# A change to a kernel

A Trainium2 kernel in raw Bass. Each change is traced through the code before it is run; then its result is given, and at the end why.

## The inputs

From the reference program:

~~~python
D_MODEL = 1024
BATCH = 1
SEQ = 256
DEPTH = 2
GRID_W = 64
CTX_LEN = 256
N_EVEN = (DEPTH + 1) // 2
N_ODD = DEPTH // 2
EPS = 1e-6
ROPE_HEAD_DIM = 64
ROPE_FREQS = ROPE_HEAD_DIM // 4
ROPE_BASE = 10000.0
SC_WIDTH = D_MODEL // 2
DA_HEADS = 4
DA_HEAD_DIM = ROPE_HEAD_DIM
DA_V_DIM = 2 * DA_HEAD_DIM
DA_QK_WIDTH = DA_HEADS * 2 * DA_HEAD_DIM
DA_WIDTH = DA_HEADS * DA_V_DIM
Q_BLOCK = 128
EVEN_SPLITS = (SC_WIDTH, 2 * SC_WIDTH, 3 * SC_WIDTH, 3 * SC_WIDTH + DA_QK_WIDTH, 3 * SC_WIDTH + 2 * DA_QK_WIDTH)
EVEN_IN = 3 * SC_WIDTH + 2 * DA_QK_WIDTH + DA_WIDTH
EVEN_OUT = SC_WIDTH + DA_WIDTH
POOL_WINDOWS = (2, 4, 8, 16)
POOL_RADII = tuple(w // 2 for w in POOL_WINDOWS)
POOL_GROUPS = 4
POOL_WIDTH = D_MODEL // 2
POOL_GROUP_DIM = POOL_WIDTH // POOL_GROUPS
RET_HEADS = 4
RET_QK_DIM = ROPE_HEAD_DIM
RET_V_DIM = 2 * RET_QK_DIM
RET_QK_WIDTH = RET_HEADS * RET_QK_DIM
RET_WIDTH = RET_HEADS * RET_V_DIM
RET_CHUNK = 128
ODD_OUT = POOL_WIDTH + RET_WIDTH
CHUNK = 64
def setup_inputs(seed=0):
    out = dict(first_inputs(seed))
    for name, value in second_inputs(seed + 1).items():
        if name != "x":
            out[name + "_2"] = value
    return out
def setup_inputs(seed=0):
    import zlib
    import numpy as np
    out = dict(_drawn_inputs(seed))
    spreads = {}
    factors = {'da_q_norm': 8.0,
     'da_k_norm': 8.0,
     'da_lq1': 8.0,
     'da_lk1': 8.0,
     'da_lq2': 8.0,
     'da_lk2': 8.0,
     'da_subln_g': 5.304,
     'pool_scale': 5.709,
     'ret_gn_g': 8.0,
     'ffn_conv_b': 8.0,
     'gdn_norm_w_2': 8.0,
     'hgrn_lb_logits_2': 8.0,
     'hgrn_norm_w_2': 8.0,
     'gla_w_gk2_2': 3.185,
     'gla_b_gk_2': 8.0,
     'gla_norm_w_2': 22.282}
    for name, (base, spread) in spreads.items():
        noise = np.random.default_rng([zlib.crc32(name.encode()), seed]).standard_normal(out[name].shape)
        drawn = base * np.exp(spread * noise) if base else spread * noise
        out[name] = __import__('jax').numpy.asarray(drawn.astype(out[name].dtype))
    for name, factor in factors.items():
        out[name] = (out[name] * factor).astype(out[name].dtype)
    return out
~~~

## The kernel

This version passes the check below. Parts that the changes do not touch are left out, as marked.

~~~python
from contextlib import ExitStack
import numpy as np
import concourse.bass as bass
from concourse import mybir
ACT = mybir.ActivationFunctionType
ALU = mybir.AluOpType
AXX = mybir.AxisListType.X
F32 = mybir.dt.float32
F32R = mybir.dt.float32r
I32 = mybir.dt.int32
D = 1024
KC = 8
# ... lines 13 to 24 left out
def token(key, sem, value, when=0.0):
    return (key, sem, value, when)
# ... lines 27 to 34 left out
    for _, count in instruction.ins.outs[0].ap[1:]:
        n *= count
    return n
class Engine:
    def __init__(self, engine, sem, fixed=0.0, rate=0.0):
        self.engine = engine
        self.sem = sem
        self.fixed, self.rate = fixed, rate
        self.count = 0
        self.clock = 0.0
        self.passed = {}
    def wait(self, *tokens):
        for tok in tokens:
# ... lines 48 to 52 left out
            key, sem, value, when = tok
            self.clock = max(self.clock, when)
            if self.passed.get(key, 0) < value:
                self.engine.wait_ge(sem, value)
# ... lines 57 to 60 left out
    def done(self, instruction, half=False):
        self.count += 1
        instruction.then_inc(self.sem, 1)
# ... lines 64 to 67 left out
    def last(self):
        return token(id(self), self.sem, self.count, self.clock + HOP)
class ScalarEngine(Engine):
    def activation(self, out, src, func, **kw):
# ... lines 72 to 77 left out
        return self.engine.activation(out, src, func, **kw)
    def __call__(self, *tokens):
        self.before = self.clock
# ... lines 81 to 83 left out
    def dma_start(self, dst, src):
        return self.engine.dma_start(dst, src)
class TensorEngine(Engine):
# ... lines 87 to 89 left out
    def matmul(self, out, lhs, rhs, **kw):
        instruction = self.engine.matmul(out, lhs, rhs, **kw)
        n, m = columns_out(instruction), 1
        for _, count in instruction.ins.ins[1].ap[1:]:
# ... lines 94 to 97 left out
    def transpose(self, out, src, ident):
        self.clock += 0.11
        return self.engine.transpose(out, src, ident)
class Slot:
    def __init__(self, t, free=()):
        self.t = t
        self.free = list(free)
        self.held = False
# ... lines 106 to 108 left out
class Pair:
    def __init__(self, hi, lo, at=None):
        self.hi, self.lo, self.at = hi, lo, at
class Ring:
    def __init__(self, slots):
        self.slots = list(slots)
# ... lines 115 to 118 left out
    def take(self):
        free = [s for s in self.slots if not s.held]
        assert free, "no slot is free"
        s = min(free, key=lambda s: ready_at(s.free))
        self.slots.remove(s)
        self.slots.append(s)
# ... lines 125 to 131 stand in the diff
        sem = lambda name: ctx.enter_context(nc.semaphore(name))
        self.sem = sem
        self.pe = TensorEngine(nc.tensor, sem("pe_done"))
        self.act = ScalarEngine(nc.scalar, sem("act_done"), 0.1, 0.00083)
        self.dve = Engine(nc.vector, sem("dve_done"), 0.07, 0.00105)
        self.pool = Engine(nc.gpsimd, sem("pool_done"), 0.15, 0.0021)
        self.dma_clock = 0.0
        self.sp = Engine(nc.sync, None)
        self.banks = [Slot(ctx.enter_context(nc.psum_tensor(f"bank{i}", [128, 512], F32))) for i in range(8)]
        self.plan = plan
        self.phase_tok = []
        self.raws, self.splits = [], []
# ... lines 144 to 150 stand in the diff
        self.side = None
        self.small_free = []
        self.sides = []
        self.pending_split = None
        self.enough = 99
    def sb(self, name, shape, dt=F32, ctx=None):
        self.named += 1
        return (ctx or self.ctx).enter_context(self.nc.sbuf_tensor(f"{name}_{self.named}", shape, dt))
# ... lines 159 to 163 left out
    def arrival(self, key, sem, value, size, *after):
        self.dma_clock = max([self.dma_clock] + [ready_at(t) for t in after]) + size / 350e3
        return token(key, sem, value, self.dma_clock + 2.0)
    def beside(self, *gens):
        for g in gens:
            self.sides.append([0.0, g])
# ... lines 170 to 184 left out
    def tick(self):
        self.prepare_units()
        self.step()
    def until(self, condition):
        while not condition():
            self.prepare_units()
# ... lines 191 to 201 left out
    def claim(self, ring, n=1):
        while not ring.ready(n):
            yield True
        slots = [ring.take() for _ in range(n)]
# ... lines 206 to 213 left out
    def add_split(self, hi, lo, free, units=None):
        slot = Slot((hi, lo), free)
        slot.limit = None if units is None else self.used + units
        self.splits.append(slot)
    def add_weight_buffers(self, nraw, nsplit, ctx, units=None):
        for _ in range(nraw):
            r = Slot(self.sb("raw", [128, 2048], ctx=ctx), self.phase_tok)
            r.sem = self.sem(f"raw_in{len(self.raws)}")
            r.loads = 0
            self.raws.append(r)
        for _ in range(nsplit):
            self.add_split(self.sb("whi", [128, 1024], F32R, ctx=ctx), self.sb("wlo", [128, 1024], F32R, ctx=ctx),
                           self.phase_tok, units)
    def load_blocks(self):
        while self.loaded < len(self.plan) and any(not r.held for r in self.raws):
            slot = [r for r in self.raws if not r.held][0]
            self.raws.remove(slot)
            self.raws.append(slot)
            slot.held = True
            kind, src = self.plan[self.loaded]
            dst = slot.t[:, :].rearrange("p (k c) -> p k c", k=BLOCK_ROWS[kind])
            self.sp(slot.free).dma_start(dst, src).then_inc(slot.sem, 16)
            slot.loads += 1
            arrived = self.arrival(("raw", id(slot)), slot.sem, 16 * slot.loads, 1 << 20, slot.free)
            self.block[self.loaded] = (slot, arrived)
            self.loaded += 1
    def split_slot(self):
        now = max(self.pe.clock, self.act.clock)
        last = lambda s: s.limit is not None and s.limit <= self.split_n + LAST
        self.splits = [s for s in self.splits if s.limit is None or s.held or self.split_n < s.limit]
        free = [s for s in self.splits if not s.held]
        return min(free, key=lambda s: (not last(s), max(now, ready_at(s.free)), s.limit is None)) if free else None
    def split_hi(self):
        u = self.split_n
        raw, arrived = self.block[u // 2]
        kind, j = self.plan[u // 2][0], u % 2
        out = self.split_slot()
        self.splits.remove(out)
        self.splits.append(out)
        out.held = True
        if kind == "cols":
            src = raw.t[:, :].rearrange("p (k c) -> p k c", k=8)[:, :, 128 * j:128 * j + 128]
            hi, lo = [a[:, :].rearrange("p (k c) -> p k c", k=8) for a in out.t]
        else:
            src = raw.t[:, 1024 * j:1024 * j + 1024]
            hi, lo = [a[:, :] for a in out.t]
        t_hi = self.act.done(self.act(arrived, out.free).activation(hi, src, ACT.Copy))
        self.split_n += 1
        self.pending_split = (u, out, raw, arrived, src, hi, lo, t_hi)
    def split_lo(self):
        u, out, raw, arrived, src, hi, lo, t_hi = self.pending_split
        self.pending_split = None
        e = self.dve if max(self.dve.clock, ready_at(t_hi)) + 1.15 < max(self.pool.clock, ready_at(t_hi)) + 2.3 + POOL_LATER else self.pool
        t_lo = e.done(e(arrived, out.free, t_hi).tensor_tensor(lo, src, hi.bitcast(F32), ALU.subtract))
        self.units[u] = (out, t_lo)
        if u % 2:
            raw.release(raw.read, t_lo)
            self.load_blocks()
        raw.read = t_lo
    def can_split(self):
        self.load_blocks()
        if self.pending_split or self.split_n >= 2 * len(self.plan) or self.split_n // 2 not in self.block:
# ... lines 276 to 278 left out
    def prepare_units(self, most=99):
        if len(self.units) >= self.enough:
            return
        end = self.split_n + most
        while self.split_n < end or self.pending_split:
            if self.pending_split and ready_at(self.pending_split[-1]) <= max(self.pe.clock, self.dve.clock, self.pool.clock):
                self.split_lo()
            elif self.split_n < end and self.can_split() and ready_at(self.block[self.split_n // 2][1]) <= max(self.pe.clock, self.act.clock):
                self.split_hi()
            else:
                break
    def unit(self):
        self.load_blocks()
        while self.used not in self.units:
            if self.pending_split:
                self.split_lo()
            else:
                self.split_hi()
        self.used += 1
        return self.units.pop(self.used - 1)
    def raw_block(self):
# ... lines 300 to 306 stand in the diff
    return [("cols", w[:, c:c + 256].rearrange("(k p) c -> p k c", p=128)) for c in range(c0, c0 + ncols, 256)]
def plan_rows(w, r0, nrows):
    return [("rows", w[r:r + 256, :].rearrange("(k p) c -> p k c", p=128)) for r in range(r0, r0 + nrows, 256)]
def plan_tokv(w, c0):
    return [("tokv", w[512 * i:512 * i + 512, c0:c0 + 512].rearrange("(k p) c -> p k c", p=128)) for i in range(2)]
# ... lines 312 to 317 left out
NPARAM = sum(n for _, n in PARAMS)
CONSTS = [("ident", 128), ("upper", 128), ("blk2", 2), ("ropec", 256), ("ropes", 256)]
NCONST = sum(n for _, n in CONSTS)
# ... lines 321 to 326 left out
def rsqrt_small(core, out, src, scale, eps, *after, arg=None):
    arg = out if arg is None else arg
    tok = core.dve.done(core.dve(*after).tensor_scalar(arg, src, scale, eps, ALU.mult, ALU.add))
# ... lines 330 to 332 left out
class Norm:
    def __init__(self, core, n, sums, bank, squares, acc):
        self.core, self.n, self.sums, self.bank = core, n, sums, bank
        self.nt = n // 128
        self.squares, self.acc = squares, acc
        self.k = 0
    def chunk(self, x, tok):
        core, n = self.core, self.n
        act, dve, acc = core.act, core.dve, self.acc
        if self.k == 0:
            self.q_tok = act.done(act(tok, acc.free).activation(acc.t[:, 0:n], x, ACT.Square))
            self.x0, self.s_tok = x, tok
        else:
            s = self.squares.take()
            t = act.done(act(tok, s.free).activation(s.t[:, 0:n], x, ACT.Square))
            if self.sums:
                first = self.x0 if self.k == 1 else acc.t[:, 256:512]
                self.s_tok = dve.done(dve(tok, self.s_tok, acc.free).tensor_tensor(acc.t[:, 256:512], first, x, ALU.add))
            adder = core.pool if self.k < KC - 2 else dve
            self.q_tok = adder.done(adder(t, self.q_tok).tensor_tensor(acc.t[:, 0:n], acc.t[:, 0:n], s.t[:, 0:n], ALU.add))
            s.release(self.q_tok)
        self.k += 1
    def sum_partitions(self):
        acc, core = self.acc, self.core
        e = core.pe(self.s_tok, self.bank.free)
        first = True
        if self.sums:
            for i in range(self.nt):
                e.matmul(self.bank.t[:, 8 + i:9 + i], acc.t[:, 256 + 128 * i:384 + 128 * i], core.ones[:, 0:1],
                         start=first, stop=True, skip_group_check=True)
                first = False
        core.pe(self.q_tok)
        for i in range(self.nt):
            ins = e.matmul(self.bank.t[:, i:i + 1], acc.t[:, 128 * i:128 * i + 128], core.ones[:, 0:1],
                           start=first, stop=True, skip_group_check=True)
            first = False
        self.done = core.pe.done(ins)
        acc.release(self.done)
    def spread(self, tok, col_ap, bank, c0, nt=None):
        pe = self.core.pe
        e = pe(tok, bank.free)
        for i in range(nt or self.nt):
            ins = e.matmul(bank.t[:, c0 + 128 * i:c0 + 128 * i + 128], col_ap[:, i:i + 1].to_broadcast([128, 128]),
                           self.core.ident, start=(i == 0), stop=True, skip_group_check=True)
        return pe.done(ins)
# ... lines 378 to 393 left out
def cols_group(core, outs, starts, xh, xl, chunk_tok, *after, n=512):
# ... lines 395 to 397 left out
    for k in range(KC):
        for i, (out, start, (slot, split)) in enumerate(zip(outs, starts, units)):
            e = core.pe(chunk_tok(k), split)
            hi, lo = [a[:, 128 * k:128 * k + 128] for a in slot.t]
            ins = triple(e, out, hi, lo, xh[:, k, 0:n], xl[:, k, 0:n], start and k == 0, k == KC - 1)
            if k == KC - 1:
                done.append(core.pe.done(ins))
# ... lines 405 to 411 left out
class Rows:
    def __init__(self, core, outs, starts, nk, tail=2):
        self.ntail = tail
        self.core, self.outs, self.starts, self.nk = core, outs, starts, nk
        self.k = 0
        self.tail = []
    def chunk(self, yh, yl, *after):
        core = self.core
        slot, split = core.unit()
        if self.k >= self.nk - self.ntail:
            self.tail.append((slot, split, yh, yl, list(after)))
            self.k += 1
            return None
        for f, out in enumerate(self.outs):
            e = core.pe(split, *after)
            hi, lo = [a[:, 128 * f:128 * f + 128] for a in slot.t]
            ins = triple(e, out, hi, lo, yh, yl, self.starts[f] and self.k == 0, False)
            if f < KC - 1:
                core.tick()
        done = core.pe.done(ins)
        slot.release(done)
        core.tick()
        self.k += 1
        return done
    def last(self, f):
        for slot, split, yh, yl, after in self.tail:
# ... lines 438 to 445 left out
def setup(core, params, consts):
    core.par_t = core.sb("params", [128, NPARAM])
    core.con_t = core.sb("consts", [128, NCONST])
    core.in_sem = core.sem("small_in")
    core.in_n = 0
    core.par = columns(core.par_t, PARAMS)
    core.con = columns(core.con_t, CONSTS)
    core.ident = core.con["ident"]
    core.upper = core.con["upper"]
    core.sp().dma_start(core.par_t[:, :], params).then_inc(core.in_sem, 16)
    core.sp().dma_start(core.con_t[:, :], consts).then_inc(core.in_sem, 16)
    core.small = core.arrival("small", core.in_sem, 32, 1 << 19)
    core.ones_t = core.sb("ones", [128, 128])
    core.ones = core.ones_t
    core.ones_tok = core.dve.done(core.dve().memset(core.ones_t[:, :], 1.0))
    core.small_t = core.sb("small", [128, 64])
    core.vectors = core.sb("vectors", [128, 8])
    core.vectors_free = None
    core.exponent = core.sb("exponent", [128, 16])
    core.exponent_tok = core.pool.done(core.pool().memset(core.exponent[:, :], -0.5))
def load_small(core, dst, src, name):
# ... lines 467 to 473 stand in the diff
    def into_columns(b, slot, tok):
        e = pe(tok, core.small, cols.free)
        for f in range(2):
            c = 4 * b + 2 * f
            ins = e.matmul(cols.t[:, c:c + 2], slot.t[0:2, 128 * f:128 * f + 128], core.ident[0:2, 0:2],
# ... lines 479 to 482 left out
    for b in range(8):
# ... lines 484 to 486 left out
        e = pe(arrived, sc_tok, bank.free)
        for k in range(KC):
            ins = e.matmul(bank.t[0:2, 0:256], sc[:, k, :], w[:, k, :], start=(k == 0), stop=(k == KC - 1))
        done = pe.done(ins)
        raw.release(done)
        core.load_blocks()
        slot = stage.take()
        tok = act.done(act(done, slot.free).activation(slot.t[0:2, 0:256], bank.t[0:2, 0:256], ACT.Copy))
        bank.release(tok)
# ... lines 496 to 501 stand in the diff
    tok = dve.done(dve(done, core.small).tensor_tensor(mod[0][:, :, 0:16], p, b, ALU.add))
    cols.release(tok)
    return tok
def modulation_buffers(core, ctx):
    return ([Slot(core.sb(f"modw{i}", [128, 512], ctx=ctx)) for i in range(3)],
            [Slot(core.sb(f"modacc{i}", [128, 512], ctx=ctx)) for i in range(2)])
def modulation_rest(core, w, acc, mod, mod_w, sc, sc_tok):
    dve, pe, sp = core.dve, core.pe, core.sp
    sems = [core.sem(f"modw_in{i}") for i in range(3)]
    steps = [(0, c0, 2) for c0 in range(2048, 6144, 512)]
    steps += [(1, c0, 2 if c0 < 2048 else 1) for c0 in range(0, 6144, 512)]
    loads = [(l, c0, k) for l, c0, _ in steps for k in range(KC)]
    arrived = {}
    def load(n):
        if n < len(loads):
            l, c0, k = loads[n]
            s = w[n % 3]
            sp(s.free).dma_start(s.t[:, :], mod_w[l, 128 * k:128 * k + 128, c0:c0 + 512]).then_inc(sems[n % 3], 16)
            arrived[n] = core.arrival(("modw", n % 3), sems[n % 3], 16 * (n // 3 + 1), 1 << 18, s.free)
# ... lines 521 to 523 left out
    for l, c0, nv in steps:
        tok = [acc[0].free, acc[1].free]
        for k in range(KC):
            yield arrived[n]
            for v in range(nv):
                e = dve(arrived[n], sc_tok, tok[v])
                if k == 0:
                    ins = e.tensor_scalar(acc[v].t[:, :], w[n % 3].t[:, :], sc[:, k, v:v + 1], None, ALU.mult)
                else:
                    ins = e.scalar_tensor_tensor(out=acc[v].t[:, :], in0=w[n % 3].t[:, :], scalar=sc[:, k, v:v + 1],
# ... lines 534 to 551 left out
        tok = dve.done(dve(done).tensor_tensor(
            mod[l][:, 0:nv, f0:f0 + 4], bank.t[:, 0:4 * nv].rearrange("p (v f) -> p v f", v=nv), b, ALU.add))
# ... lines 554 to 556 left out
class Attention:
    def __init__(self, core, ctx, yh, yl, tmp):
        self.core, self.yh, self.yl, self.tmp = core, yh, yl, tmp
        sb = lambda name, shape: core.sb(name, shape, ctx=ctx)
        slots = lambda name, n, shape: Ring([Slot(sb(f"{name}{i}", shape), core.phase_tok) for i in range(n)])
        self.q = slots("att_q", 2, [128, 512])
        self.kx = slots("att_k", 2, [128, 512])
        self.shuf = slots("att_shuf", 1, [128, 256])
        self.p = slots("att_p", 4, [128, 512])
        self.pt = slots("att_pt", 1, [128, 4, 256])
        self.ptc = slots("att_ptc", 1, [128, 2, 256])
        self.v = sb("att_v", [128, 4, 512])
        self.v_tok = []
        self.small = slots("att_small", 2, [128, 56])
        self.rope = sb("att_rope", [128, 4, 256])
        self.cols = sb("att_cols", [128, 8])
        self.heads = {}
    def prepare(self):
        core, dve, par, con = self.core, self.core.dve, self.core.par, self.core.con
# ... lines 576 to 592 left out
        core, act, dve, pool = self.core, self.core.act, self.core.dve, self.core.pool
# ... lines 594 to 616 left out
    def head(self, h):
        core, act, dve, pe, side = self.core, self.core.act, self.core.dve, self.core.pe, self.core.side
# ... lines 619 to 635 left out
        _, r_tok = rsqrt_small(core, s[:, 8:16], stat.t[:, 8:16], 1.0 / 64, 1e-6, done, sm.free)
# ... lines 637 to 639 left out
        src = s[:, 8:16].rearrange("p (t m) -> p t m", t=4).unsqueeze(3).to_broadcast([128, 4, 2, 64])
# ... lines 641 to 655 left out
        for job in ("lat0", "lat1", "ctx"):
# ... lines 657 to 696 left out
            else:
# ... lines 698 to 710 left out
                for m in range(2):
# ... lines 712 to 714 left out
                    sc = s[:, 4 + m:8 + m:2]
# ... lines 716 to 787 left out
class Conv:
    def __init__(self, core, ctx, yh, yl):
        self.core, self.yh, self.yl = core, yh, yl
        self.c = Ring([Slot(core.sb(f"conv_c{i}", [128, 512], ctx=ctx), core.phase_tok) for i in range(2)])
        self.pad = core.sb("conv_pad", [128, 2, 258], ctx=ctx)
        self.pad_free = core.pool.done(core.pool(core.phase_tok).memset(self.pad[:, :, :], 0.0))
        self.held = []
# ... lines 795 to 801 left out
        core, dve = self.core, self.core.dve
# ... lines 803 to 815 left out
        core, dve, act = self.core, self.core.dve, self.core.act
# ... lines 817 to 828 left out
def modulate_chunks(core, x, n, groups, rows, done, out, t_ring, toks):
    act, dve, pool = core.act, core.dve, core.pool
    stage = []
    for k in range(KC + 1):
        if k < KC:
            t = t_ring.take()
            tok = dve.done(dve(done, t.free).tensor_tensor(t.t[:, 0:n], x[:, k, 0:n], rows.t[:, 0:n], ALU.mult))
            t_u = [pool.done(pool(tok, mtok).tensor_scalar(t.t[:, cs], t.t[:, cs], a[:, k:k + 1], b[:, k:k + 1], ALU.mult, ALU.add))
                   for cs, a, b, mtok in groups]
            stage.append((t, act.done(act(t_u).activation(out.hi[:, k, 0:n], t.t[:, 0:n], ACT.Copy))))
        if k:
            t, t_hi = stage[k - 1]
            t_lo = dve.done(dve(t_hi).tensor_tensor(out.lo[:, k - 1, 0:n], t.t[:, 0:n], out.hi[:, k - 1, 0:n].bitcast(F32), ALU.subtract))
            t.release(t_lo)
            toks.append(t_lo)
        yield
# ... lines 845 to 847 left out
def rms_small(core, norm, eps):
    s, n = core.small_t, norm.nt
    t_s, tok = rsqrt_small(core, s[:, 0:n], norm.bank.t[:, 0:n], 1.0 / D, eps, norm.done, core.small_free)
    norm.bank.release(t_s)
    return tok
def spread_rows(core, norm, tok, bank, rows, count, first=0):
    done = norm.spread(tok, core.small_t[:, first:first + count], bank, 0, count)
    core.small_free = [done]
    tok = core.act.done(core.act(done, rows.free).activation(rows.t[:, 0:128 * count], bank.t[:, 0:128 * count], ACT.Copy))
    bank.release(tok)
    return tok
# ... lines 859 to 869 left out
    hi_tok, toks = {}, []
    core.enough = 4 * 256 // n if norm else 99
# ... lines 872 to 929 left out
def enter_rms(core, norm, x, n, raw, raw_toks, out, groups, banks, stat_bank, row_bank, rows, t_ring, pairs):
    act, dve = core.act, core.dve
    norm.bank = stat_bank
    wide = n == 512
    small, chunk_tok, ends = [], [], {}
    def stats():
        norm.sum_partitions()
        small.append(rms_small(core, norm, 1e-6))
        core.enough = 99
        core.prepare_units(2)
    def spread():
        row_tok = spread_rows(core, norm, small[0], row_bank, rows, n // 128)
        small.append(modulate_chunks(core, x, n, groups, rows, row_tok, out, t_ring, chunk_tok))
        for _ in range(EARLY):
            next(small[1])
# ... lines 945 to 950 left out
    done = raw_group(core, outs, raw, raw_toks, n, stats, spread, [b.free for b in banks])
    for _ in small[1]:
        core.prepare_units()
    s, r = core.vectors, rows.t
    rows.free = []
# ... lines 956 to 967 left out
    def correct(n, first, second):
# ... lines 969 to 972 left out
        for half, i in enumerate((first, second)):
            tok = dve.done(dve(tok).tensor_tensor(a.t[:, 256 * half:256 * half + 256], banks[i].t[:, 0:256], r[:, 0:256], ALU.mult))
        banks[second].release(tok)
        for half, i in enumerate((first, second)):
# ... lines 977 to 979 left out
    def finished(n, bank, tok, row_reader):
        ends[n] = (bank, tok)
        if len(ends) == 2:
            core.vectors_free = [tok]
            rows.release(row_reader, chunk_tok[-1])
    core.beside(*([correct_wide(i) for i in range(2)] if wide else [correct(n, *p) for n, p in enumerate(pairs)]))
    return ends, chunk_tok
# ... lines 987 to 989 left out
def layer0(core, x2, x_tok, A, B, mod, modab, mod_w, sc, modbuf):
    pe, act, dve = core.pe, core.act, core.dve
    par = core.par
    def groups(half, toks):
        return [(slice(256 * v, 256 * v + 256), modab[:, 0, half, v, :], mod[0][:, v, 24 * half:24 * half + 8], toks[v])
                for v in range(2)]
    def gated(g0):
        def update(f, src, done):
            for v in range(2):
                cs = slice(256 * v, 256 * v + 256)
                tok = dve.done(dve(done, core.mod_tok[(0, g0 // 8)]).scalar_tensor_tensor(
                    out=x2[:, f, cs], in0=src[:, cs], scalar=mod[0][:, v, g0 + f:g0 + f + 1], in1=x2[:, f, cs],
# ... lines 1002 to 1004 left out
    with ExitStack() as ph:
        xh, xl = A.hi, A.lo
        yh, yl = B.hi[:, :, 0:512], B.lo
        core.y_tok = {}
        tmp = Ring([Slot(core.sb(f"tmp{i}", [128, 512], ctx=ph)) for i in range(6)])
        side_banks = core.banks[4:8]
        main = Ring(core.banks[0:4])
        core.side = Ring(side_banks)
        att = Attention(core, ph, yh, yl, tmp)
        conv = Conv(core, ph, yh, yl)
        sc_tok = act.done(act(core.small).activation(sc[:, :, 0], par["c"], ACT.Silu))
        sc_tok = act.done(act().activation(sc[:, :, 1], par["cc"], ACT.Silu))
# ... lines 1017 to 1032 stand in the diff
        for h in range(2):
            att.project(h, "q", banks[h], done[h])
        def tiles(handler, js):
            for j in js:
                bank = core.obtain(main)
                handler(j, bank, cols_tile(core, bank.t[:, :], xh, xl, True, bank.free))
        tiles(lambda j, bank, done: att.project(j, "k", bank, done), (0, 1))
        core.beside(att.head(0), att.head(1))
        banks = [core.obtain(main) for _ in range(4)]
        for part in range(4):
            dones = tokv_unit(core, banks, part, 4, xh, xl, *[b.free for b in banks])
        att.values(banks, dones)
        tiles(conv.c_tile, (0, 1))
        tiles(conv.x_tile, (0, 1))
        tiles(lambda j, bank, done: att.project(j, "q", bank, done), (2, 3))
        tiles(lambda j, bank, done: att.project(j, "k", bank, done), (2, 3))
        core.beside(att.head(2), att.head(3))
# ... lines 1050 to 1054 left out
        ab = [scale_cols(core, modab[:, 0, 1, v, :], par["n2g"][:, 0:8], mod[0][:, v, 32:40], core.mod_tok[(0, 4)],
                         core.mod_tok[(0, 3)]) for v in range(2)]
        core.until(main.all_free)
        banks = core.banks[0:4]
        ends = cols_group(core, [b.t[:, :] for b in banks], [True] * 4, yh, yl, core.mixed, *[b.free for b in banks])
        core.until(core.side.all_free)
        core.side = Ring([])
        def last(f):
            if f >= 4:
                ends.append(cols_tile(core, core.banks[f].t[:, :], yh, yl, True, core.banks[f].free))
            return ends[f]
        norm = Norm(core, 512, False, None, tmp, tmp.take())
        halves512 = [slice(0, 256), slice(256, 512)]
        raw_toks = finish(core, last, core.banks, lambda f: core.banks[f].t, gated(16), norm, x2, 512, 1, A,
                          [(halves512[v], modab[:, 0, 1, v, :]) for v in range(2)], [mod[0][:, v, 24:32] for v in range(2)], ab)
        core.mark()
    with ExitStack() as ph:
        more = core.sb("ffn_h", [128, NF - 16, 512], ctx=ph)
        over = [core.over(f"ffn_h_{part}", [128, 8, 512], at) for part, at in zip(("hi", "lo"), A.at)]
        h = [part[:, j, :] for part in over for j in range(8)]
# ... lines 1075 to 1078 left out
        tmp = Ring([Slot(core.sb(f"tmp{i}", [128, 512], ctx=ph), core.phase_tok) for i in range(4)])
        rows = Slot(core.sb("rows", [128, 512], ctx=ph), core.phase_tok)
        ends, chunk_tok = enter_rms(core, norm, x2, 512, A, raw_toks, B, groups(1, ab), core.banks[0:4], core.banks[4],
                                    core.banks[5], rows, tmp, None)
        core.side = Ring(core.banks[7:8])
# ... lines 1084 to 1129 left out
        core.side = Ring([])
        rows = Rows(core, [b.t[:, :] for b in core.banks], [True] * 8, NF)
# ... lines 1132 to 1138 left out
        norm = Norm(core, 512, False, None, tmp, tmp.take())
        ab = [scale_cols(core, modab[:, 1, 0, v, :], par["n1g"][:, 8:16], mod[1][:, v, 8:16], core.mod_tok[(1, 1)],
# ... lines 1141 to 1170 left out
    rows = Rows(core, outs, starts, NF, 4)
# ... lines 1172 to 1249 left out
class Retention:
    def __init__(self, core, ctx, yh, yl, tmp, tables, gate, tab, spare):
        self.core, self.yh, self.yl, self.tmp = core, yh, yl, tmp
        sb = lambda name, shape: core.sb(name, shape, ctx=ctx)
        self.q = spare[:, 0:2, :]
        self.k = sb("ret_k", [128, 2, 512])
        self.v = sb("ret_v", [128, 4, 512])
        self.mask = sb("ret_mask", [128, 4, 4, 256])
        self.am = Ring([Slot(sb(f"ret_a{i}", [128, 4, 256]), core.phase_tok) for i in range(2)])
        self.shuf = Ring([Slot(spare[:, 2 + i, :]) for i in range(2)])
        self.gate = gate
        self.lg = sb("ret_lg", [128, 8])
        self.s = Ring([Slot(sb(f"ret_s{i}", [128, 8]), core.phase_tok) for i in range(2)])
        self.tab, self.tables = tab, tables
        self.q_tok, self.k_tok, self.v_tok, self.mask_tok, self.gate_tok = {}, {}, [], {}, {}
    def load_tables(self, free):
        core = self.core
        for s in self.shuf.slots:
            s.free = list(free)
        s = core.sem("ret_tab_in")
        src = self.tables.rearrange("p (a b) -> p a b", a=12)
        core.sp(free).dma_start(self.tab[0], src[:, 0:8, :]).then_inc(s, 16)
        core.sp().dma_start(self.tab[1], src[:, 8:12, :]).then_inc(s, 16)
        self.tab_tok = core.arrival("ret_tab", s, 32, 3 << 19, free)
    def masks(self):
        core, act, dve, pool = self.core, self.core.act, self.core.dve, self.core.pool
# ... lines 1276 to 1295 left out
        core, dve, pool = self.core, self.core.dve, self.core.pool
# ... lines 1297 to 1306 left out
        core, act, dve, pe, side = self.core, self.core.act, self.core.dve, self.core.pe, self.core.side
# ... lines 1308 to 1311 left out
        toks = []
        banks = yield from core.claim(side, 2)
# ... lines 1314 to 1367 left out
class Pooling:
    def __init__(self, core, ctx, yh, yl, tmp, pool_w, counts, inv, inv_free):
        self.core, self.yh, self.yl, self.tmp = core, yh, yl, tmp
        self.w = core.sb("pool_w", [128, 4, 128], ctx=ctx)
        self.inv = inv
        s = core.sem("pool_in")
        core.sp(core.phase_tok).dma_start(self.w[:, :, :], pool_w.rearrange("g c d -> c g d")).then_inc(s, 16)
        core.sp(inv_free).dma_start(self.inv[:, :, :], counts.rearrange("p (g t) -> p g t", g=4)).then_inc(s, 16)
        self.in_tok = core.arrival("pool_in", s, 32, 3 << 18, inv_free)
        self.pad = [core.sb(f"pool_v{g}", [128, 272], ctx=ctx) for g in range(4)]
        self.sum = [core.sb(f"pool_s{i}", [128, 272], ctx=ctx) for i in range(2)]
        self.sum_free = core.phase_tok
        self.zero = None
        for g in range(4):
            self.zero = core.pool.done(core.pool(core.phase_tok).memset(self.pad[g][:, :], 0.0))
    def group(self, g, bank, c, done):
        core, act, dve, pe, pool = self.core, self.core.act, self.core.dve, self.core.pe, self.core.pool
# ... lines 1385 to 1389 left out
        src, n, width = v, 1, 272
        free = self.sum_free
        for step in range(g + 1):
# ... lines 1393 to 1395 left out
            src, n = dst, 2 * n
# ... lines 1397 to 1410 left out
        core.y_tok[g] = t_lo
def layer1(core, x2, A, B, raw_toks, ab, mod, modab, norm, d, main_banks, side_banks):
# ... lines 1413 to 1419 left out
    with ExitStack() as ph:
# ... lines 1421 to 1425 left out
        core.y_tok = {}
        tmp = Ring([Slot(core.sb(f"tmp{i}", [128, 512], ctx=ph), core.phase_tok) for i in range(4)])
        core.side = Ring(side_banks)
        ret = Retention(core, ph, yh, yl, tmp, d["ret_tables"], x2[:, 0:4, 256:512], tab, spare)
        rows = tmp.take()
        groups = [(slice(256 * v, 256 * v + 256), modab[:, 1, 0, v, :], mod[1][:, v, 0:8], ab[v]) for v in range(2)]
        ends, chunk_tok = enter_rms(core, norm, x2, 512, B, raw_toks, A, groups, main_banks, side_banks[0], side_banks[1],
# ... lines 1433 to 1458 left out
        rotate_q(bank, cols_group(core, outs, starts, xh, xl, chunk_tok.__getitem__, bank.free, n=256))
        banks = [core.obtain(main) for _ in range(4)]
        for part in range(4):
# ... lines 1462 to 1477 left out
        rows = Rows(core, outs, starts, 8)
# ... lines 1479 to 1484 left out
        core.side = Ring(side_banks[3:4])
        norm = Norm(core, 256, False, None, tmp, tmp.take())
        ab = scale_cols(core, modab[:, 1, 1, 0, :], par["n2g"][:, 8:16], mod[1][:, 0, 32:40], core.mod_tok[(1, 4)], core.mod_tok[(1, 3)])
# ... lines 1488 to 1492 left out
    with ExitStack() as ph:
        tmp = Ring([Slot(core.sb(f"tmp{i}", [128, 256], ctx=ph), core.phase_tok) for i in range(6)])
        rows = Slot(core.sb("rows", [128, 512], ctx=ph), core.phase_tok)
        core.add_weight_buffers(0, 3, ph, 3 * NF)
        core.side = Ring([])
        ends, chunk_tok = enter_rms(core, norm, x2, 256, A, raw_toks, B, [(all256, modab[:, 1, 1, 0, :], mod[1][:, 0, 24:32], ab)],
                                    side_banks, main_banks[0], main_banks[1], rows, tmp, [(0, 2), (1, 3)])
        rows = ffn_256(core, side_banks, main_banks, B, ends, chunk_tok, conv_combine(core, tmp, 1), ph)
        toks = finish(core, rows.last, main_banks, half_ap(main_banks), gated(40), None, x2, 256, 2, A, [(all256, None)], None)
# ... lines 1502 to 1532 left out
def enter_norm(core, norm, x, raw, raw_toks, out, gain, bias, banks, stat_bank, row_bank, rows, t_ring, pairs):
    act, dve = core.act, core.dve
    norm.bank = stat_bank
    small, chunk_tok, x_toks, ends = [], [], [], {}
    def stats():
        norm.sum_partitions()
        small.append(layer_norm_small(core, norm))
        core.enough = 99
        core.prepare_units(2)
    def spread():
        row_tok = spread_rows(core, norm, small[0], row_bank, rows, 4, 4)
        small.append(normalize_chunks(core, x, gain, bias, rows, row_tok, out, t_ring, chunk_tok, x_toks))
        for _ in range(EARLY):
            next(small[1])
# ... lines 1547 to 1549 left out
    for _ in small[1]:
# ... lines 1551 to 1576 left out
class Gdn:
    def __init__(self, core, ctx, j, d, yh, yl, tmp, con2, o):
        self.core, self.j, self.yh, self.yl, self.tmp, self.con2 = core, j, yh, yl, tmp, con2
        sb = lambda name, shape: core.sb(name, shape, ctx=ctx)
        slots = lambda name, n, shape: Ring([Slot(sb(f"{name}{i}", shape), core.phase_tok) for i in range(n)])
        self.wba = sb("gdn_wba", [128, 8, 16])
        s = core.sem(f"gdn_ba{j}")
        core.sp(core.phase_tok).dma_start(self.wba[:, :, :], d["gdn_w_in_2"][j][:, 4096:4112].rearrange("(k p) c -> p k c", p=128)).then_inc(s, 16)
        self.ba_in = core.arrival(f"gdn_ba{j}", s, 16, 1 << 16)
        self.g = sb("gdn_g", [128, 8, 16])
        self.qkv = slots("gdn_qkv", 6, [128, 2, 256])
        self.o = o
        self.o_tok = {}
        self.sum_tok = None
        self.work = slots("gdn_work", 2, [128, 4992])
        self.held = {}
    def gates(self, x, x_tok):
        core, act, dve, pe = self.core, self.core.act, self.core.dve, self.core.pe
# ... lines 1595 to 1629 left out
        core, act, dve = self.core, self.core.act, self.core.dve
# ... lines 1631 to 1654 left out
    def pair(self, p):
        core, act, dve, pe, pool, side = self.core, self.core.act, self.core.dve, self.core.pe, self.core.pool, self.core.side
        ident, ones, con2, g = core.ident, core.ones, self.con2, self.g
        while not self.sum_tok or any((which, p) not in self.held for which in range(3)):
# ... lines 1659 to 1676 left out
        XF = carve(2, 4, 128)
# ... lines 1678 to 1761 left out
        t_x = dve.done(dve(t_p).tensor_tensor(X[:, 1, :, :], eye, P32, ALU.subtract))
        flat = lambda w: X[:, w, :, :].rearrange("p i c -> p (i c)")
        x_tok = dve.done(dve(t_x).transpose(flat(0), flat(1)))
        for lv in range(1, 5):
# ... lines 1766 to 1784 left out
            t_x = dve.done(dve(done).tensor_tensor(flat(0), flat(0), b.t[:, 0:128], ALU.subtract))
            b.release(t_x)
            x_tok = dve.done(dve(t_x).transpose(flat(1), flat(0)))
# ... lines 1788 to 1811 left out
        for r in (0, 2):
            r1, r2 = slice(32 * r, 32 * r + 32), slice(32 * r + 32, 32 * r + 64)
            t = dve.done(dve(done, t_c).tensor_scalar(XF[r2, 0, :, r1], b.t[r2, 0:128].rearrange("p (i c) -> p i c", i=4), -1.0, None, ALU.mult))
            x_tok = dve.done(dve(done, t_c).tensor_scalar(XF[r1, 1, :, r2], b2.t[r1, 0:128].rearrange("p (i c) -> p i c", i=4), -1.0, None, ALU.mult))
# ... lines 1816 to 1832 left out
        x_tok = dve.done(dve(done).tensor_scalar(XF[lo, 1, :, up], b.t[lo, 0:256].rearrange("p (i c) -> p i c", i=4), -1.0, None, ALU.mult))
# ... lines 1834 to 1883 left out
        _, t = rsqrt_small(core, sm[:, 36:40], sm[:, 32:36], 1.0 / 128 ** 2, 1e-6, t)
# ... lines 1885 to 1931 left out
def block_ffn(core, i, x, raw, out, raw_toks, norm, main_banks, side_banks):
    par = core.par
    cols = lambda name: par[name][:, 8 * i:8 * i + 8]
    with ExitStack() as ph:
        tmp = Ring([Slot(core.sb(f"tmp{n}", [128, 256], ctx=ph), core.phase_tok) for n in range(6)])
        rows = Slot(core.sb("rows", [128, 512], ctx=ph), core.phase_tok)
        core.add_weight_buffers(0, 3, ph, 3 * NF)
        ends, chunk_tok, _ = enter_norm(core, norm, x, raw, raw_toks, out, cols("mlg"), cols("mlb"), side_banks, main_banks[0],
                                        main_banks[1], rows, tmp, [(0, 2), (1, 3)])
        rows = ffn_256(core, side_banks, main_banks, out, ends, chunk_tok, swiglu_combine(core, tmp), ph)
        norm = Norm(core, 256, True, None, tmp, core.acc)
# ... lines 1943 to 1946 left out
def enter_mixer(core, i, x, raw, out, raw_toks, norm, main_banks, side_banks, tmp):
    par = core.par
    cols = lambda name: par[name][:, 8 * i - 8:8 * i]
    rows = tmp.take()
    ends, chunk_tok, x_toks = enter_norm(core, norm, x, raw, raw_toks, out, cols("flg"), cols("flb"), main_banks, side_banks[0],
# ... lines 1952 to 1963 left out
        core.y_tok = {}
        tmp = Ring([Slot(core.sb(f"tmp{n}", [128, 512], ctx=ph), core.phase_tok) for n in range(6)])
        core.side = Ring(side_banks)
# ... lines 1967 to 1987 left out
        norm, raw_toks = out_rows(core, i, x, inp, y, main_banks, tmp, 3)
    norm, raw_toks = block_ffn(core, i, x, inp, y, raw_toks, norm, main_banks, side_banks)
    return inp, y, raw_toks, norm
class Decay:
    def __init__(self, core, ctx, work):
        self.core = core
        self.work = [Slot(core.sb(f"decay{i}", [128, 6976], ctx=ctx), core.phase_tok) for i in range(work)]
        self.free = Ring(self.work)
# ... lines 1996 to 2006 left out
    def levels(self, w):
# ... lines 2008 to 2031 left out
        _, c_tok = yield from compact(w.k, w.q, eye, [q_tok, k_tok])
# ... lines 2033 to 2156 left out
def layer_hgrn(core, i, d, x, raw, out, raw_toks, norm, main_banks, side_banks):
    act, dve, pool = core.act, core.dve, core.pool
    par = core.par
    with ExitStack() as ph:
# ... lines 2161 to 2169 left out
        ends, _ = enter_mixer(core, i, x, raw, out, raw_toks, norm, main_banks, side_banks, tmp)
# ... lines 2171 to 2248 left out
def layer_gla(core, i, d, x, raw, out, raw_toks, norm, main_banks, side_banks):
    act, dve, pool, pe = core.act, core.dve, core.pool, core.pe
    par = core.par
    with ExitStack() as ph:
# ... lines 2253 to 2259 left out
        s = core.sem("gla_in")
        core.sp(core.phase_tok).dma_start(wgk[:, :, :], d["gla_w_in_2"][0][:, 3072:3088].rearrange("(k p) c -> p k c", p=128)).then_inc(s, 16)
        core.sp().dma_start(wgk2[:, :], d["gla_w_gk2_2"][0]).then_inc(s, 16)
# ... lines 2263 to 2330 left out
def plan_layer0(d):
    ev, up, down = d["ev_w_in"][0], d["ffn_w_up"][0], d["ffn_w_down"][0]
    plan = plan_cols(d["mod_w"][0], 0, 2048)
    plan += plan_cols(ev, 1536, 256) + plan_cols(ev, 2048, 256) + plan_tokv(ev, 2560)
    plan += plan_cols(ev, 512, 256) + plan_cols(ev, 1024, 256) + plan_cols(ev, 1792, 256) + plan_cols(ev, 2304, 256)
    plan += plan_cols(ev, 0, 256) + plan_cols(ev, 768, 256) + plan_cols(ev, 1280, 256) + plan_cols(ev, 256, 256)
    plan += plan_cols(d["ev_w_out"][0], 0, 1024)
    for j in range(NF // 2):
        plan += plan_cols(up, 256 * j, 256) + plan_cols(up, FF + 256 * j, 256)
    return plan + plan_rows(down, 0, FF)
def plan_layer1(d):
    od, up, down = d["od_w_in"][0], d["ffn_w_up"][1], d["ffn_w_down"][1]
    plan = plan_cols(od, 768, 256) + plan_cols(od, 512, 256) + plan_tokv(od, 1024) + plan_cols(od, 1536, 512)
    plan += plan_cols(od, 256, 256) + plan_cols(od, 0, 256)
    for r in (512, 768, 256, 0):
        plan += plan_rows(d["od_w_out"][0], r, 256)
    return plan + plan_ffn(up, down)
def plan_ffn(up, down):
    plan = []
# ... lines 2350 to 2359 left out
def build_first(core, d, x2, x_tok, A):
    with ExitStack() as blk:
        B = operand_pair(core, "b", 4, blk)
        mod = [core.sb(f"mod{l}", [128, 2, 48], ctx=blk) for l in range(2)]
        modab = core.sb("mod_ab", [128, 2, 2, 2, 8], ctx=blk)
        sc = core.sb("silu_c", [128, 8, 2], ctx=blk)
        modbuf = modulation_buffers(core, blk)
        norm, raw_toks, ab = layer0(core, x2, x_tok, A, B, mod, modab, d["mod_w"], sc, modbuf)
        return layer1(core, x2, A, B, raw_toks, ab, mod, modab, norm, d, core.banks[0:4], core.banks[4:8])
# ... lines 2369 to 2378 left out
def build_second(core, d, consts2, x, A, x_toks, layers=4):
    with ExitStack() as blk:
        con2 = core.sb("consts2", [128, NCONST2], ctx=blk)
        s = core.sem("consts2_in")
        core.sp(core.phase_tok).dma_start(con2[:, :], consts2).then_inc(s, 16)
# ... lines 2384 to 2417 left out
def plan_hgrn(d, i):
    w = d["hgrn_w_in_2"][0]
    plan = plan_cols(w, 0, 512) + plan_cols(w, 1024, 512) + plan_cols(w, 512, 512) + plan_cols(w, 1536, 512)
    plan += plan_tokv(w, 2048) + plan_tokv(w, 2560) + plan_cols(w, 3072, 1024)
    return plan + plan_rows(d["hgrn_w_out_2"][0], 0, 1024) + plan_ffn2(d, i)
def plan_gla(d, i):
    w = d["gla_w_in_2"][0]
    plan = plan_cols(w, 512, 512) + plan_cols(w, 0, 512) + plan_tokv(w, 1024) + plan_tokv(w, 1536) + plan_cols(w, 2048, 1024)
    return plan + plan_rows(d["gla_w_out_2"][0], 0, 1024) + plan_ffn2(d, i)
def plan_gdn(d, i, j):
    w = d["gdn_w_in_2"][j]
    plan = []
    for p in range(4):
        for which in range(3):
            plan += plan_cols(w, 1024 * which + 256 * p, 256)
    plan += plan_cols(w, 3072, 1024)
    return plan + plan_rows(d["gdn_w_out_2"][j], 0, 1024) + plan_ffn2(d, i)
def plan_second(d, layers=4):
    plan = []
    for i in range(layers):
        plan += plan_gdn(d, i, i // 3) if i % 3 == 0 else plan_hgrn(d, i) if i == 1 else plan_gla(d, i)
    return plan
def plan_ffn2(d, i):
    return plan_ffn(d["ffn_w_in_2"][i], d["ffn_w_down_2"][i])
def pack_columns(inputs):
# ... lines 2443 to 2463 left out
    return np.ascontiguousarray(np.concatenate([parts[name] for name, _ in PARAMS], axis=1))
# ... lines 2465 to 2473 left out
def shape_constants():
# ... lines 2475 to 2485 left out
    }
    return np.ascontiguousarray(np.concatenate([parts[name].astype(np.float32) for name, _ in CONSTS], axis=1))
WEIGHTS = [
    "mod_w", "ev_w_in", "ev_w_out", "ffn_w_up", "ffn_w_down", "od_w_in", "od_w_out", "pool_w", "gdn_w_in_2",
    "gdn_w_out_2", "hgrn_w_in_2", "hgrn_w_out_2", "gla_w_in_2", "gla_w_gk2_2", "gla_w_out_2", "ffn_w_in_2", "ffn_w_down_2",
# ... lines 2491 to 2504 stand in the diff
            core.sp(toks[k]).dma_start(out[:, k, :], x2[:, k, 0:256]).then_inc(out_done, 16)
        core.sp(token("out_done", out_done, 16 * KC))
def kernel(**inputs):
    import concourse.bacc as bacc
    from concourse.bass_utils import run_bass_kernel_spmd
# ... lines 2510 to 2523 left out
~~~

## The check

Each version is built for the chip and then run in the instruction-level simulator with its race detector on. The run must end, and the outputs must be finite and agree with the reference within bounds. A version can fail by a data race, a semaphore race, a deadlock, NaN or inf, wrong values, a read of memory that it has not written, or a refusal by the build. The simulator fills memory that was never written with NaN and refuses most reads of bytes that still belong to an earlier tile.

## Change 1, to the kernel above

~~~diff
--- before.py
+++ after.py
@@ -125,7 +125,7 @@
         s.held = True
         return s
 class Core:
-    def __init__(self, nc, ctx, plan):
+    def __init__(self, nc, ctx, plan, whole=0):
         self.nc = nc
         self.ctx = ctx
         self.named = 0
@@ -144,7 +144,7 @@
         self.add_weight_buffers(NRAW, NSPLIT, ctx)
         self.loaded = 0
         self.block = {}
-        self.split_n = 0
+        self.split_n = 2 * whole
         self.units = {}
         self.used = 0
         self.mod_tok = {}
@@ -300,7 +300,6 @@
         self.load_blocks()
         b = self.used // 2
         self.used += 2
-        self.split_n = self.used
         return self.block[b]
 BLOCK_ROWS = {"cols": 8, "rows": 2, "tokv": 4}
 def plan_cols(w, c0, ncols):
@@ -467,7 +466,7 @@
     s = core.sem(name)
     core.sp().dma_start(dst, src).then_inc(s, 16)
     return (name, s, 16)
-def modulation_start(core, mod, sc, sc_tok, stage, banks):
+def modulation_start(core, mod, sc, sc_tok, stage, banks, between):
     pe, act, dve = core.pe, core.act, core.dve
     cols = core.banks[7]
     before = None
@@ -496,6 +495,9 @@
         if before:
             into_columns(*before)
         before = (b, slot, tok)
+        if b in between:
+            between[b]()
+        core.prepare_units()
     done = into_columns(*before)
     p = cols.t[:, 0:32].rearrange("p (f v) -> p v f", v=2)
     b = core.par["mod_b"][:, 0:16].unsqueeze(1).to_broadcast([128, 2, 16])
@@ -1017,16 +1019,20 @@
         att.prepare()
         norm = Norm(core, 512, False, core.banks[5], tmp, tmp.take())
         for k in range(KC):
-            norm.chunk(x2[:, k, :], x_tok)
-        norm.sum_partitions()
+            norm.chunk(x2[:, k, :], x_tok[k // 2])
         rows = tmp.take()
-        r_done = spread_rows(core, norm, rms_small(core, norm, 1e-6), core.banks[4], rows, 4)
-        m_tok = modulation_start(core, mod, sc, sc_tok, att.p, core.banks[0:2])
+        state = []
+        def stats():
+            norm.sum_partitions()
+            state.append(rms_small(core, norm, 1e-6))
+        def spread():
+            state.append(spread_rows(core, norm, state[0], core.banks[4], rows, 4))
+        m_tok = modulation_start(core, mod, sc, sc_tok, att.p, core.banks[0:2], {3: stats, 5: spread})
         ab = [scale_cols(core, modab[:, 0, 0, v, :], par["n1g"][:, 0:8], mod[0][:, v, 8:16], m_tok) for v in range(2)]
         core.beside(modulation_rest(core, *modbuf, mod, mod_w, sc, sc_tok))
         chunk_tok = []
-        for _ in modulate_chunks(core, x2, 512, groups(0, ab), rows, r_done, A, tmp, chunk_tok):
-            pass
+        for _ in modulate_chunks(core, x2, 512, groups(0, ab), rows, state[1], A, tmp, chunk_tok):
+            core.prepare_units()
         rows.release(chunk_tok[-1])
         banks = [main.take() for _ in range(2)]
         done = cols_group(core, [b.t[:, :] for b in banks], [True] * 2, xh, xl, chunk_tok.__getitem__, *[b.free for b in banks])
@@ -2491,14 +2497,19 @@
 ]
 def program(nc, params, consts, consts2, x_t, ctx_t, out_t, d):
     with ExitStack() as ctx:
-        core = Core(nc, ctx, plan_layer0(d) + plan_layer1(d) + plan_second(d))
+        core = Core(nc, ctx, plan_layer0(d) + plan_layer1(d) + plan_second(d), 8)
         setup(core, params, consts)
         x2 = core.sb("x", [128, 8, 512])
         x_in, out_done = core.sem("x_in"), core.sem("out_done")
-        core.act().dma_start(x2[:, :, 0:256], x_t.rearrange("(k p) t -> p k t", p=128)).then_inc(x_in, 16)
-        core.act().dma_start(x2[:, :, 256:512], ctx_t.rearrange("(k p) t -> p k t", p=128)).then_inc(x_in, 16)
+        core.load_blocks()
+        x_tok = []
+        for i in range(4):
+            for v, src in enumerate((x_t, ctx_t)):
+                part = src.rearrange("(k p) t -> p k t", p=128)[:, 2 * i:2 * i + 2, :]
+                core.sp().dma_start(x2[:, 2 * i:2 * i + 2, 256 * v:256 * v + 256], part).then_inc(x_in, 16)
+            x_tok.append(core.arrival("x_in", x_in, 32 * i + 32, 1 << 19))
         A = operand_pair(core, "a", 8, ctx)
-        toks = build_first(core, d, x2, core.arrival("x_in", x_in, 32, 1 << 21), A)
+        toks = build_first(core, d, x2, x_tok, A)
         toks = build_second(core, d, consts2, x2, A, toks)
         out = out_t.rearrange("(k p) t -> p k t", p=128)
         for k in range(KC):
~~~

### Trace

1. Hunks in order.
 - `Core.__init__` gains `whole=0`, and `split_n` starts at `2 * whole`; `program` passes 8, so it starts at 16.
 - `raw_block` no longer sets `self.split_n = self.used`.
 - `modulation_start` takes `between`, calls `between[b]()` in its loop of 8, then `core.prepare_units()`. This touches the split buffers, raw slots, ACT, DVE and Pool.
 - `layer0`: `norm.chunk` waits `x_tok[k // 2]`. The sums (bank 5) and row spread (bank 4) move into `stats` at b=3 and `spread` at b=5. `modulate_chunks` takes `state[1]`, with `prepare_units` in its loop.
 - `program`: `core.load_blocks()` comes before the x loads. The two x DMAs on the ACT queue become eight on the SP queue, all on semaphore `x_in`. Four tokens carry thresholds 32, 64, 96 and 128.

2. Does `split_n` = 16 match the plan? The plan opens with `plan_cols(d["mod_w"][0], 0, 2048)`, which is 2048/256 = 8 blocks, and so 16 units. `modulation_start` loops b over 0..7 on raw blocks. `raw_block` computes `b = self.used // 2`, giving 0, 1, ..., 7, and `used` ends at 16. The first `unit()` then asks for unit 16, and the first split is u=16, block 8, j=0. The counts agree, so dropping the `split_n = self.used` line leaves the same state that it used to produce at the end.

3. Can splitting run ahead into a block that is not loaded? `can_split` tests `self.split_n // 2 not in self.block`. At b=0, block 8 is either loaded or that test stops the split. `prepare_units` then also requires the arrival to be ready before `split_hi`. `split_hi` waits on `arrived` and `out.free`, and `split_lo` waits on `arrived, out.free, t_hi`. The data order is therefore held by tokens.

4. Can raw slots starve? A raw slot held by block 8 is freed when u=17 is split, through `raw.release(raw.read, t_lo)`. Blocks 0 to 7 are loaded earlier, in plan order, and released by `raw.release(done)`. Blocks above 7 take slots only after lower blocks already have theirs, so no lower block waits on a higher one. `split_slot` returns None when nothing is free, and the tail of `can_split` is left out. Nothing printed shows a cycle.

5. `between` with keys 3 and 5. `state` is empty at the start. b=3 appends the `rms_small` token, and b=5 appends the spread token, which reads `state[0]`. After the loop, `state[1]` exists for `modulate_chunks`. Banks: `modulation_start` uses `core.banks[0:2]` and bank 7, `norm` uses bank 5, and the spread uses bank 4. No two share a bank. `rms_small` waits `norm.done` before DVE reads bank 5, and `spread_rows` copies bank 4 after `done`. `rows` is taken from `tmp` before the calls, and the accumulator earlier still, so neither slot is lent twice. This part is sound.

6. Shapes of the x loads. `x_t.rearrange("(k p) t -> p k t", p=128)[:, 2*i:2*i+2, :]` is [128, 2, 256], and the destination `x2[:, 2*i:2*i+2, 256*v:256*v+256]` is [128, 2, 256]. For i=0 it covers k 0..1, and for i=3 it covers k 6..7; v=0 covers columns 0..255 and v=1 covers 256..511. The eight pieces tile x2 exactly once. Operands and dtypes are legal.

7. What does the wait on `x_tok[0]` prove? Eight DMAs each do `.then_inc(x_in, 16)`, for a total of 128. The SP issue loop `core.sp().dma_start(...)` has no wait between them, so all eight are in flight together. `x_tok[0]` is `token("x_in", x_in, 32)`, and the intended reading is that the first two transfers have landed. The first consumer is `norm.chunk(x2[:, 0, :], x_tok[0])`, which emits the ACT square after `wait_ge(x_in, 32)`.

8. Which increments can make 32? Each DMA is 128 partitions, so k = 16 engines each post +1 as their share lands. The Trainium skill's DMA page says completion is not FIFO per issuing engine. It also says that when DMAs in flight share one semaphore, a wait can pass before the earlier one has fully landed, because the later one's early engines fill the count. Here DMA 0 may have 15 of 16 shares landed, DMA 1 also 15, and DMA 2 two: 15 + 15 + 2 = 32. The wait passes while one engine's partitions of x2[:, 0:2, 0:256] are missing.

9. Middle and last trips. `x_tok[1]` at 64 is reached in the same way from shares of DMAs 4 to 7, and so is 96 for `x_tok[2]`. `x_tok[3]` at 128 is the full total, so it alone is exact. Does a later wait repair the earlier reads? Chunks run k=0..7 in order on ACT, and the squares of k=0..5 are issued before the wait on 128 for k=6. Those reads stay exposed.

10. Does another wait cover them? `norm.chunk` for k=0 waits `tok, acc.free`, and for k=1..5 `tok, s.free`. `acc.free` and the `s.free` lists are empty for these squares and carry nothing about the x DMAs. The constants' wait `core.small` is on `small_in`, another semaphore, which no x load increments. No printed line closes it.

11. Are other shared semaphores in the printed code used at partial counts? `small_in` (32 of 32), `ret_tab_in` (32 of 32), `pool_in` (32 of 32) and `out_done` (16 * KC of the whole) are waited at the total. Raw slots each have their own `slot.sem`, and a slot's next load follows its release. Of the DMA semaphores, only `x_in` with its new thresholds 32, 64 and 96 is waited at an intermediate count with more increments outstanding.

12. Later readers of x2: `modulate_chunks` on DVE waits the spread token, which descends from `norm.sum_partitions` after all squares, including the one behind 128. That read is ordered. The fault is confined to squares 0 to 5.

13. Weighing. The split counter, slots, banks and shapes hold up. The waits for x_in at 32, 64 and 96 can be met by different increments on any schedule, since eight unordered DMAs share the semaphore. A race detector should object at the first, `x_in >= 32`. The same fault could be named a data race on x2, or if the read truly came early, a read of unwritten bytes. The ambiguous wait is met first, so a semaphore race is the forecast.

Verdict before the run: it fails with a semaphore race (chance of passing: 9 in 100).

### Result

The version failed with a semaphore race.

~~~text
SemaphoreRace: Activation (I-88) waits for semaphore $108 x_in >= 32, which can be met by SP (I-56) (incremented it to 16), SP (I-57) (incremented it to 32) and also by SP (I-62) (incremented it to 112), SP (I-63) (incremented it to 128): on hardware the wait may pass after either.
~~~

## Trying a fix

Steps 7 and 8 found this fault: Activation I-88 is the first square's wait `x_in >= 32`; SP I-56 and I-57 are the intended pair, I-62 and I-63 the last pair of the same `x_in`. Each pair needs its own semaphore and token key.

~~~diff
--- before.py
+++ after.py
@@ -2501,5 +2501,5 @@
         setup(core, params, consts)
         x2 = core.sb("x", [128, 8, 512])
-        x_in, out_done = core.sem("x_in"), core.sem("out_done")
+        x_in, out_done = [core.sem(f"x_in{i}") for i in range(4)], core.sem("out_done")
         core.load_blocks()
         x_tok = []
@@ -2507,6 +2507,6 @@
             for v, src in enumerate((x_t, ctx_t)):
                 part = src.rearrange("(k p) t -> p k t", p=128)[:, 2 * i:2 * i + 2, :]
-                core.sp().dma_start(x2[:, 2 * i:2 * i + 2, 256 * v:256 * v + 256], part).then_inc(x_in, 16)
-            x_tok.append(core.arrival("x_in", x_in, 32 * i + 32, 1 << 19))
+                core.sp().dma_start(x2[:, 2 * i:2 * i + 2, 256 * v:256 * v + 256], part).then_inc(x_in[i], 16)
+            x_tok.append(core.arrival(f"x_in{i}", x_in[i], 32, 1 << 19))
         A = operand_pair(core, "a", 8, ctx)
         toks = build_first(core, d, x2, x_tok, A)
~~~

Each `x_in` semaphore now gets two increments of 16, and 32 is its total, so no other transfer can meet the wait. Distinct keys matter because `passed` would otherwise skip the waits for chunks 2, 4 and 6. Three more semaphores are needed. The remaining risk is a fault that the first message hid, in the earlier splitting or the moved statistics; the printed tokens order both, so a pass is likely. Chance of passing: 88 in 100.

The patched version passed the check.

The run confirms the repair in the simulator; the patched version was not run on a chip. It cures the fault and gives up none of the change: the eight loads still go out with no wait between them, and each pair of chunks still waits only for its own pair of transfers. That `passed` would skip waits under a shared key rests on left-out lines of `wait`, and no run tested it. The printed code shows no other place to mend.

## Why change 1 failed

The deciding rule is that a wait proves a transfer only when no other set of increments can reach its count. The message states it, and the DMA page of the Trainium skill supports it, as step 8 says.

Before the change, `x_in` had only two loads and its one token asked for 32, their whole total, so both had to finish before the wait could pass. By that page a chip could read stale x2 in the failing version too; not run.

The trace in hindsight. The forecast was right. Steps 7 and 8 decided it; step 11 separated `x_in` from semaphores waited at their total.

Step 4 leaned on the left-out tail of `can_split`; steps 5 and 12 describe calls whose bodies are partly left out. The patched version keeps the split counter, `between` and the x shapes and passes, so those doubts are settled for the simulator only. Step 13's data race alternative is not what was reported.

To carry over. When one load is cut into several DMAs so that consumers can start early, check each wait below the semaphore's total: with the others still in flight, such a count does not say which transfer landed, even from one queue.
